# A change to a kernel

A Trainium2 kernel in raw Bass. Each change is traced through the code before it is run; then its result is given, and at the end why.

## The inputs

From the reference program:

~~~python
D_MODEL = 1024
BATCH = 1
SEQ = 256
DEPTH = 1
GRID_W = 64
MEM_LEN = 256
MEM_HEADS = 4
MEM_HEAD_DIM = 128
HEAD_DIM = 64
NA_HEADS = 8
NA_WIN_ROWS = 8
NA_WIN_COLS = 16
DIL_GROUPS = ((128, 1), (512, 4), (2048, 16))
DIL_HEADS_PER_GROUP = 4
DIL_HEADS = DIL_HEADS_PER_GROUP * len(DIL_GROUPS)
DIL_BLOCK = 128
T5_BUCKETS = 32
T5_MAX_DIST = 1024
N_EXPERTS = 32
TOP_K = 4
D_FF = D_MODEL
SWIGLU_ALPHA = 1.702
SWIGLU_LIMIT = 7.0
MOE_BLOCK = 128
RMS_EPS = 1e-6
NEG_INF = -1e30
N_BRANCH = 3
WIDTH_A = NA_HEADS * HEAD_DIM
WIDTH_B = DIL_HEADS * HEAD_DIM
WIDTH_B_OUT = DIL_HEADS_PER_GROUP * HEAD_DIM
WIDTH_C = MEM_HEADS * MEM_HEAD_DIM
IN_COLS = 3 * WIDTH_A + 3 * WIDTH_B + WIDTH_C + N_BRANCH * D_MODEL
kernel_name = "hybrid_gated_na_dilated_mem_moe_encoder"
_drawn_inputs = setup_inputs
def setup_inputs(seed: int = 0) -> dict:
    key = jax.random.key(seed)
    ks = jax.random.split(key, 24)
    f32 = jnp.float32
    nrm = lambda k, shape, s: jax.random.normal(k, shape, f32) * s
    L = DEPTH
    return {
        "x": nrm(ks[0], (BATCH, SEQ, D_MODEL), 1.0),
        "mem": nrm(ks[1], (BATCH, MEM_LEN, D_MODEL), 1.0),
        "attn_norm_g": 1.0 + nrm(ks[2], (L, D_MODEL), 0.02),
        "mem_norm_g": 1.0 + nrm(ks[3], (L, D_MODEL), 0.02),
        "w_in": nrm(ks[4], (L, D_MODEL, IN_COLS), D_MODEL ** -0.5),
        "w_mem_kv": nrm(ks[5], (L, D_MODEL, 2 * WIDTH_C), D_MODEL ** -0.5),
        "na_rpb": nrm(ks[6], (L, NA_HEADS, 2 * NA_WIN_ROWS - 1, 2 * NA_WIN_COLS - 1), 0.2),
        "t5_rel_bias": nrm(ks[7], (T5_BUCKETS, DIL_HEADS), 0.2),
        "w_branch_a": nrm(ks[8], (L, WIDTH_A, D_MODEL), WIDTH_A ** -0.5),
        "w_branch_b": nrm(ks[9], (L, WIDTH_B_OUT, D_MODEL), WIDTH_B_OUT ** -0.5),
        "w_branch_c": nrm(ks[10], (L, WIDTH_C, D_MODEL), WIDTH_C ** -0.5),
        "w_out": nrm(ks[11], (L, D_MODEL, D_MODEL), D_MODEL ** -0.5),
        "ffn_norm_g": 1.0 + nrm(ks[12], (L, D_MODEL), 0.02),
        "router_w": nrm(ks[13], (L, D_MODEL, N_EXPERTS), D_MODEL ** -0.5),
        "router_b": nrm(ks[14], (L, N_EXPERTS), 0.01),
        "expert_w_gate_up": nrm(ks[15], (L, N_EXPERTS, D_MODEL, 2 * D_FF), D_MODEL ** -0.5),
        "expert_b_gate_up": nrm(ks[16], (L, N_EXPERTS, 2 * D_FF), 0.02),
        "expert_w_down": nrm(ks[17], (L, N_EXPERTS, D_FF, D_MODEL), D_FF ** -0.5),
        "expert_b_down": nrm(ks[18], (L, N_EXPERTS, D_MODEL), 0.02),
        "final_norm_g": 1.0 + nrm(ks[19], (D_MODEL,), 0.02),
    }
def setup_inputs(seed=0):
    import zlib
    import numpy as np
    out = dict(_drawn_inputs(seed))
    spreads = {}
    factors = {'mem_norm_g': 5.021,
     'expert_b_gate_up': 5.124,
     'expert_b_down': 5.932,
     'final_norm_g': 8.055,
     'na_rpb': 2.867,
     't5_rel_bias': 6.426,
     'router_b': 3.416}
    for name, (base, spread) in spreads.items():
        noise = np.random.default_rng([zlib.crc32(name.encode()), seed]).standard_normal(out[name].shape)
        drawn = base * np.exp(spread * noise) if base else spread * noise
        out[name] = __import__('jax').numpy.asarray(drawn.astype(out[name].dtype))
    for name, factor in factors.items():
        out[name] = (out[name] * factor).astype(out[name].dtype)
    return out
~~~

## The kernel

This version passes the check below. Parts that the changes do not touch are left out, as marked.

~~~python
import math
from contextlib import ExitStack
import numpy as np
# ... lines 4 to 9 stand in the diff
AX_X = mybir.AxisListType.X
P = 128
D = 1024
KC = D // P
S = 256
T = S // P
MEM = 256
GRID_W, WIN_COLS, WIN_ROWS = 64, 16, 8
NA_HEADS, HD = 8, 64
DIL = (1, 4, 16)
DIL_WINDOW = (128, 512, 2048)
GROUP_HEADS = 4
DIL_HEADS = GROUP_HEADS * len(DIL)
MEM_HEADS, MEM_HD = 4, 128
T5_BUCKETS, T5_MAX_DIST = 32, 1024
EXPERTS, TOP_K = 32, 4
ALPHA, LIMIT, EPS = 1.702, 7.0, 1e-6
NEG = -1e30
SENTINEL = -3e38
REPLACED = -3.2e38
NO_SLOT = 4096.0
# ... lines 31 to 38 stand in the diff
IMG = 3 * P
SLOTS_W = 256
FRONT = ([("mem", i) for i in range(4)] + [("in", i) for i in (15, 16)] + [("in", i) for i in range(15)]
         + [("in", i) for i in range(17, 21)] + [("branch_a", 0), ("branch_a", 1)]
         + [("in", i) for i in range(25, 29)] + [("branch_c", 0), ("branch_c", 1)]
         + [("in", i) for i in range(21, 25)] + [("branch_b", 0)] + [("out", i) for i in range(4)])
NF = len(FRONT)
# ... lines 46 to 55 stand in the diff
           15: MEM_HD ** -0.5, 16: MEM_HD ** -0.5}
GATE_BRANCH = {**{i: (0, i - 17) for i in range(17, 21)}, **{i: (1, i - 25) for i in range(25, 29)},
               **{i: (0, i - 21) for i in range(21, 25)}}
def image_rows(u):
    kind, j, g = UNITS[u]
    return 2 * j if kind == "A" else NA_HEADS + g * GROUP_HEADS + 2 * j
def unit_blocks(u):
    kind, j, g = UNITS[u]
    if kind == "A":
# ... lines 65 to 70 stand in the diff
    w_in = t["w_in"].rearrange("l (k p) c -> (l p) k c", p=P)
    w_mem = t["w_mem_kv"].rearrange("l (k p) c -> (l p) k c", p=P)
    w_out = t["w_out"].rearrange("l (k p) c -> (l p) k c", p=P)
    w_br = {b: t[f"w_{b}"].rearrange("l (k p) c -> (l p) k c", p=P) for b in ("branch_a", "branch_b", "branch_c")}
# ... lines 75 to 77 left out
    na_rows = t["na_rows"]
    t5_scratch = nc.dram_tensor("t5_scratch", [DIL_HEADS, REL], F32, kind="Internal").ap()
    with ExitStack() as ctx:
        def sb(name, shape, dt=F32):
# ... lines 82 to 90 stand in the diff
        na_mask = sb("na_mask", [P, GRID_W])
        g_rows = sb("g_rows", [3 * KC, P])
        g_cols = sb("g_cols", [P, 4 * KC])
# ... lines 94 to 115 stand in the diff
            if len(dims) == 3:
                return flat.rearrange("p (a b c) -> p a b c", a=dims[0], b=dims[1])
# ... lines 118 to 136 stand in the diff
            place[0] += int(np.prod(dims))
            return area(at, *dims)
        brow = moe(2 * D)
        b_dn = moe(D)[0:EXPERTS, :]
        final_g = moe(D)
        iota = moe(D)
# ... lines 143 to 147 left out
        aT = moe(4, P)
# ... lines 149 to 152 left out
        keys = moe(T, EXPERTS + 4)
        okeys = moe(T, EXPERTS)
        count, extra, ends = moe(EXPERTS), moe(EXPERTS), moe(EXPERTS)
        tmp_a, tmp_b = moe(T, EXPERTS), moe(T, EXPERTS)
        ends_le = moe(MAX_OVERFLOW, EXPERTS)
# ... lines 158 to 174 stand in the diff
        chunk_used = sem("chunk_used")
        gcols_ps, gcols_ok = sem("gcols_ps"), sem("gcols_ok")
        t5_ps, t5_copied = sem("t5_ps"), sem("t5_copied")
# ... lines 178 to 186 stand in the diff
        front_evac = sem("front_evac")
        scores_ready, scores_drained = sem("scores_ready"), sem("scores_drained")
        max_ready, exp_done, probs_ready = sem("max_ready"), sem("exp_done"), sem("probs_ready")
        probs_turned, pT_dve, pT_act = sem("probs_turned"), sem("pT_dve"), sem("pT_act")
        pv_done, out_evac = sem("pv_done"), sem("out_evac")
        merged_ready = sem("merged_ready")
        x1_ready = sem("x1_ready")
        router_ps, top_ready = sem("router_ps"), sem("top_ready")
        mask_ready, rank_ps, wsel_ready = sem("mask_ready"), sem("rank_ps"), sem("wsel_ready")
        wT_ps, wT_ok = sem("wT_ps"), sem("wT_ok")
        routed = sem("routed")
        P_ready, gathered, XT_ready = sem("P_ready"), sem("gathered"), sem("XT_ready")
        PW_ready, WT_ps, WT_ready = sem("PW_ready"), sem("WT_ps"), sem("WT_ready")
        gate_ready, gu_drained, sig_ready = sem("gate_ready"), sem("gu_drained"), sem("sig_ready")
        prod_ready, act_ready = sem("prod_ready"), sem("act_ready")
        aT_ps, aT_ready, y_ready, scattered = sem("aT_ps"), sem("aT_ready"), sem("y_ready"), sem("scattered")
        final_ready = sem("final_ready")
        dve_chain = sem("dve_chain")
        eps_ready = sem("eps_ready")
        block = ctx.enter_context(nc.Block())
# ... lines 207 to 213 stand in the diff
            dims = [list(d) for d in ap.ap]
            return bass.AP(ap.tensor, ap.offset, dims[:axis] + [[0, n]] + dims[axis:])
        def reversed_tiles(ap):
            dims = [list(d) for d in ap.ap]
            step, n = dims[-1]
            return bass.AP(ap.tensor, ap.offset + (P - 1) * step, dims[:-1] + [[P * step, n // P], [-step, P]])
        @block.sync
        def _(sp):
            sp.dma_start(mem_raw, t["mem"].rearrange("b (t p) d -> (b p) t d", p=P)).then_inc(mem_in, 16)
            sp.dma_start(ident[:], t["ident"]).then_inc(first_in, 16)
            sp.dma_start(g_rows[:], t["g_rows"]).then_inc(first_in, 16)
            for i in range(NF):
                if i == 1:
                    sp.dma_start(x[:], t["x"].rearrange("b (t p) d -> (b p) t d", p=P)).then_inc(x_in, 16)
                    sp.dma_start(t5_in[0:T5_BUCKETS, :], t["t5_rel_bias"]).then_inc(t5_in_done, 16)
                    sp.dma_start(t5_in[T5_BUCKETS:T5_BUCKETS + 3, :], t["group_of_head"]).then_inc(t5_in_done, 16)
                    sp.dma_start(onehot[:], t["bucket_onehot"]).then_inc(t5_in_done, 16)
                if i >= FRONT_RING:
                    sp.wait_ge(chunk_used, i - FRONT_RING + 1)
                kind, n = FRONT[i]
                dst = ring[:, i % FRONT_RING, :]
                if kind in ("mem", "in", "out"):
                    src = {"mem": w_mem, "in": w_in, "out": w_out}[kind][:, :, n * SLOTS_W:(n + 1) * SLOTS_W]
                    dst = dst.rearrange("p (k c) -> p k c", k=KC)
                elif kind == "branch_b":
                    src, dst = w_br[kind], dst.rearrange("p (k c) -> p k c", k=2)
# ... lines 240 to 250 stand in the diff
                        src = w_gu[bass.ds(e, 1), :, j, :].rearrange("o p c -> (o p) c")
                        dst = ring[:, r, :]
                    else:
                        src = w_dn[bass.ds(e, 1), :, 2 * (j - KC):2 * (j - KC) + 2, :].rearrange("o p k c -> (o p) k c")
                        dst = ring[:, r, :].rearrange("p (k c) -> p k c", k=2)
                    sp.dma_start(dst, src).then_inc(landed[r], 16)
            def first_lap(n):
                def wait_for(j):
                    c = EXPERT_CHUNKS * n + j
# ... lines 260 to 276 stand in the diff
                        sp.wait_ge(chunk_used, it * (4 * EXPERT_CHUNKS) + (NF + EXPERT_CHUNKS * q + j - RING + 1))
                    load_expert(it * 4 + q, it * 4 + q, EXPERT_CHUNKS * q, q % 2, wait_for)
            sp.wait_ge(routed, 1)
            n_over = sp.value_load(ovf[0:1, MAX_OVERFLOW:MAX_OVERFLOW + 1], min_val=0, max_val=MAX_OVERFLOW)
            with sp.If(0 < n_over):
                with sp.Fori(0, MAX_OVERFLOW) as b:
                    with sp.If(b < n_over):
                        e_b = sp.value_load(ovf[0:1, bass.ds(b, 1)], min_val=0, max_val=EXPERTS - 1)
                        def wait_for(j):
                            sp.wait_ge(chunk_used, b * EXPERT_CHUNKS + (NF + EXPERT_CHUNKS * (EXPERTS - 1) + j + 1))
                        load_expert(e_b, b + EXPERTS, 0, 0, wait_for)
            sp.wait_ge(final_ready, 1)
            sp.dma_start(t["out"].rearrange("b (t p) d -> (b p) t d", p=P), final).then_inc(out_saved, 16)
            sp.wait_ge(out_saved, 16)
        @block.gpsimd
# ... lines 292 to 317 stand in the diff
            last.then_inc(normed, 1)
        @block.tensor
        def _(pe):
            def mm(out, lhsT, rhs, start, stop, **kw):
                return nc.tensor.matmul(out, lhsT, rhs, start=start, stop=stop, **kw)
            def turn(src, m, first_bank):
                pe.wait_ge(normed, m + 1)
                for k in range(KC):
# ... lines 326 to 328 left out
                    if k % 2:
                        last.then_inc(turned, 1)
            pe.wait_ge(first_in, 32)
            nc.tensor.transpose(ps[:, 6, 0:3 * KC], g_rows[:], ident[0:3 * KC, 0:3 * KC]).then_inc(gcols_ps, 1)
            turn(mem_n, 0, 0)
            def head_scores(u):
                kind, j, g = UNITS[u]
                pe.wait_ge(front_evac, {"C": 6, "A": 12, "B": 21}[kind])
# ... lines 337 to 344 stand in the diff
                        if kind == "C":
                            h = 2 * j + hh
                            last = mm(out, qkT[:, 20 + h, tt * P:(tt + 1) * P], mkT[:, h, :], True, True)
                        else:
                            qb, kb, _ = unit_blocks(u)
                            rows = slice(64 * hh, 64 * hh + 64)
                            last = mm(out, qkT[rows, qb, tt * P:(tt + 1) * P], qkT[rows, kb, :], True, True)
                last.then_inc(scores_ready, 1)
            def turn_probs(u):
                pe.wait_ge(probs_ready, u + 1)
                if u == 0:
                    pe.wait_ge(t5_copied, 1)
# ... lines 357 to 365 left out
            def attend(u):
# ... lines 367 to 372 left out
                for kt in range(T):
                    for hh in range(2):
# ... lines 375 to 377 left out
                        _, _, vc = unit_blocks(u)
# ... lines 379 to 386 left out
                last.then_inc(pv_done, 1)
            def turn_x1(s):
                pe.wait_ge(front_evac, OUT0 + s + 1)
                for k in range(2):
                    for tt in range(T):
                        last = nc.tensor.transpose(ps[:, 2 + s, k * S + tt * P:k * S + (tt + 1) * P],
                                                   x[:, tt, (2 * s + k) * P:(2 * s + k + 1) * P], ident[:])
                last.then_inc(x1_turned, 1)
            def router_part(s):
                pe.wait_ge(x1T_dve if s % 2 else x1T_act, s // 2 + 1)
# ... lines 397 to 412 stand in the diff
                chunk = ring[:, i % FRONT_RING, :]
                prev_y = i and FRONT[i - 1][0].startswith("branch")
# ... lines 415 to 442 stand in the diff
                    first = {"branch_a": 0, "branch_c": 20, "branch_b": 8}[kind]
                    halves, kc = (2, 2) if kind == "branch_b" else (1, 4)
                    chunk = chunk.rearrange("p (k h c) -> p k h c", k=kc, h=halves)
                    for half in range(halves):
                        for tt in range(T):
# ... lines 448 to 454 stand in the diff
                    s = STEP_AFTER[i]
                    if s < NU:
                        head_scores(s)
                    if 0 <= s - TURN_LAG < NU:
# ... lines 459 to 461 left out
                if kind == "branch_b":
                    for half in range(2):
                        pe.wait_ge(merged_ready, half + 1)
                        for k in range(4 * half, 4 * half + 4):
# ... lines 466 to 468 left out
                            if k % 2:
                                last.then_inc(turned, 1)
            turn_x1(3)
            pe.wait_ge(consts_in, 80)
# ... lines 473 to 485 left out
            mm(ps[:, 7, 64:64 + EXPERTS], ones[:], mask[:, 1, :], False, True).then_inc(rank_ps, 1)
# ... lines 487 to 499 left out
            def expert(n, c, fills, wt_slot, bias_slot, bias_fill, xt, xt_fill, gather):
                def slot(j):
                    return ring_slot(c + j)
                def chunk_landed(j):
                    pe.wait_ge(landed[slot(j)], (fills + ((c + j) // RING + 1 + front_fills(slot(j)))) * 16)
                pe.wait_ge(brow_in[bias_slot], bias_fill)
# ... lines 506 to 510 left out
                for k in range(KC):
# ... lines 512 to 516 left out
                    last.then_inc(chunk_used, 1)
# ... lines 518 to 532 left out
                for j in range(KC, EXPERT_CHUNKS):
# ... lines 534 to 540 left out
                    last.then_inc(chunk_used, 1)
# ... lines 542 to 550 left out
            pe.wait_ge(late_in, 48)
# ... lines 552 to 587 left out
        def _(act):
            def square_sums(src, junk, m, before=None):
                for tt in range(T):
                    last = nc.scalar.activation(junk[:, tt, :], src[:, tt, :], ACT.Square, accum_out=sumsq[:, m, tt:tt + 1])
                last.then_inc(sq_done, 1)
# ... lines 593 to 615 stand in the diff
                act.wait_ge(max_ready, o + 1)
                for hh in range(2):
                    for tt in range(T):
                        p = scores[:, u % 4, hh, tt, :]
                        last = nc.scalar.activation(p, p, ACT.Exp, bias=neg_max[:, o, 2 * hh + tt:2 * hh + tt + 1],
# ... lines 621 to 628 stand in the diff
                        act.wait_ge(t5_saved, 16)
                    src = ps[:, i % 2, :].rearrange("p (t c) -> p t c", t=2)
                    if kind == "mem":
                        if n < 2:
                            e = nc.scalar.copy(mkT[:, 2 * n:2 * n + 2, :], src)
# ... lines 634 to 638 left out
                    elif n in QKT:
                        e = nc.scalar.mul(qkT[:, QKT[n]:QKT[n] + 2, :], src, Q_SCALE.get(n, 1.0))
                    elif n in V_COL:
                        e = nc.scalar.copy(v[:, :, V_COL[n]:V_COL[n] + 256], src)
                    else:
# ... lines 644 to 649 stand in the diff
                    if 0 <= u < NU:
                        act.wait_ge(probs_turned, u + 1)
                        if u >= 2:
                            act.wait_ge(pv_done, u - 1)
                        nc.scalar.copy(pT[:, u % 2, 1], ps[:, 7, :].rearrange("p (k q) -> p k q", k=2)).then_inc(pT_act, 1)
# ... lines 655 to 659 left out
                    if 0 <= u < NU and u == last_unit_of(OUTPUT_OF[u]):
                        kind_u, j, g = UNITS[u]
                        o = OUTPUT_OF[u]
                        act.wait_ge(pv_done, u + 1)
                        if kind_u == "C":
                            e = nc.scalar.copy(qkT[:, 20 + 2 * j:22 + 2 * j, :],
                                               ps[:, 4 + o % 2, :].rearrange("p (h q) -> p h q", h=2))
                        else:
# ... lines 668 to 674 stand in the diff
                    if c:
                        act.wait_ge(square_parts, c)
                    for tt in range(T):
                        last = nc.scalar.activation(sq_tmp[:, tt, :], x[:, tt, c * SLOTS_W:(c + 1) * SLOTS_W], ACT.Square,
# ... lines 679 to 689 left out
            nc.scalar.activation(rstd[:, 2, :], sumsq[:, 2, :], ACT.Sqrt, scale=1.0 / D, bias=eps[:, 0:1]).then_inc(std_ready, 1)
# ... lines 691 to 703 left out
            def expert(n, wt_slot, gathered_next):
                act.wait_ge(WT_ps, n + 2)
                nc.scalar.copy(WT[:, wt_slot, :], ps[:, 3, 0:S]).then_inc(WT_ready, 1)
# ... lines 707 to 709 left out
                act.wait_ge(chunk_used, NF + EXPERT_CHUNKS * (n + 1))
                nc.scalar.copy(y_sb, ps[:, 3, :]).then_inc(y_ready, 1)
# ... lines 712 to 725 left out
        def _(dve):
            vec = nc.vector
            links = [0]
            def link(i):
                links[0] += 1
                i.then_inc(dve_chain, 1)
                dve.wait_ge(dve_chain, links[0])
            def normalise(src, dst, m):
                dve.wait_ge(std_ready, m + 1)
                link(vec.reciprocal(rstd[:, m, :], rstd[:, m, :]))
# ... lines 736 to 751 stand in the diff
            vec.tensor_copy(g_cols[:, 0:3 * KC], ps[:, 6, 0:3 * KC]).then_inc(gcols_ok, 1)
# ... lines 753 to 760 stand in the diff
                if kind.startswith("branch"):
                    dve.wait_ge(chunk_used, i + 1)
                    dve.wait_ge(front_evac, i)
                    for half in range(2 if kind == "branch_b" else 1):
# ... lines 765 to 770 left out
                        else:
                            link(vec.tensor_tensor(g, g, y, ALU.mult))
                            last = vec.tensor_tensor(m, m, g, ALU.add)
                            if kind == "branch_b":
                                last.then_inc(merged_ready, 1)
                    if kind == "branch_b":
                        dve.wait_ge(merged_ready, 2)
                        last = vec.memset(b_tmp[:], 0.0)
                    last.then_inc(front_evac, 1)
                if kind == "out":
                    dve.wait_ge(chunk_used, i + 1)
# ... lines 782 to 784 left out
                    if n in (1, 3):
                        if n == 3:
                            dve.wait_ge(front_evac, NF)
# ... lines 788 to 796 left out
                if i in STEP_AFTER:
                    s = STEP_AFTER[i]
                    if s < NU:
                        kind_u, j, g = UNITS[s]
                        dve.wait_ge(scores_ready, s + 1)
# ... lines 802 to 810 stand in the diff
                            src = ps[:, 2:4, tt * S:(tt + 1) * S]
                            dst = scores[:, s % 4, :, tt, :]
                            if kind_u == "C":
                                last = vec.tensor_copy(dst, src)
                            else:
                                last = vec.tensor_tensor(dst, src, image[:, b, :, P - P * tt:P - P * tt + S], ALU.add)
                        last.then_inc(scores_drained, 1)
                        dve.wait_ge(scores_drained, s + 1)
# ... lines 819 to 821 left out
                        if s == last_unit_of(o):
# ... lines 823 to 825 left out
                            vec.tensor_scalar(neg_max[:, o, :], row_max[:, s, :], -1.0, None, ALU.mult).then_inc(max_ready, 1)
                    u = s - TURN_LAG
                    if 0 <= u < NU:
                        dve.wait_ge(probs_turned, u + 1)
                        if u >= 2:
                            dve.wait_ge(pv_done, u - 1)
                        vec.tensor_copy(pT[:, u % 2, 0], ps[:, 6, :].rearrange("p (k q) -> p k q", k=2)).then_inc(pT_dve, 1)
                    if s < NU and s == last_unit_of(OUTPUT_OF[s]):
# ... lines 834 to 840 left out
                        link(vec.reciprocal(inv_sum[:, o, :], total))
                        for w in range(NU):
                            if OUTPUT_OF[w] == o:
# ... lines 844 to 850 stand in the diff
            dve.wait_ge(std_ready, 3)
            vec.reciprocal(rstd[:, 2, :], rstd[:, 2, :]).then_inc(rstd_ready, 1)
            dve.wait_ge(parts_ps, 1)
            vec.tensor_copy(router_parts, ps[:, 6, 0:S]).then_inc(parts_in, 1)
# ... lines 855 to 861 left out
            vec.tensor_scalar(neg_top, top8[:, :, 0], -1.0, None, ALU.mult).then_inc(top_ready, 1)
# ... lines 863 to 871 left out
            vec.tensor_tensor(w_sel, prob_m, bcast(w_inv, 2, EXPERTS), ALU.mult).then_inc(wsel_ready, 1)
# ... lines 873 to 885 left out
            dve.wait_ge(late_in, 48)
            gather_matrix(0, BLK, iota[:, 0:BLK])
            keys_at[1] = slice(1, 2)
            gather_matrix(BLK, BLK, iota[:, 0:BLK]).then_inc(P_ready, 1)
            dve.wait_ge(wT_ps, 1)
            vec.tensor_copy(wT_sel, ps[0:EXPERTS, 1, 0:S]).then_inc(wT_ok, 1)
# ... lines 892 to 906 left out
            vec.tensor_copy(ovf[:, MAX_OVERFLOW:], ends[:, EXPERTS - 1:EXPERTS]).then_inc(routed, 1)
            def expert(n, key_tile, slots, e):
# ... lines 909 to 913 left out
                dve.wait_ge(chunk_used, NF + EXPERT_CHUNKS * n + KC)
# ... lines 915 to 918 left out
                vec.scalar_tensor_tensor(up_c, up_c, 1.0, gate_c, ALU.add, ALU.mult).then_inc(prod_ready, 1)
                dve.wait_ge(prod_ready, n + 1)
                dve.wait_ge(sig_ready, n + 1)
                vec.tensor_tensor(sig, up_c, sig, ALU.mult).then_inc(act_ready, 1)
                dve.wait_ge(aT_ps, n + 1)
                vec.tensor_copy(aT, ps[:, 2, :].rearrange("p (f s) -> p f s", f=4)).then_inc(aT_ready, 1)
# ... lines 925 to 936 left out
            with dve.If(0 < n_over):
                with dve.Fori(0, MAX_OVERFLOW) as b:
                    with dve.If(b < n_over):
# ... lines 940 to 943 left out
                        gather_matrix(0, BLK, slots).then_inc(P_ready, 1)
# ... lines 945 to 965 left out
def constants():
    rel = np.arange(REL) - (S - 1)
    onehot = np.zeros((T5_BUCKETS + 3, REL), np.float32)
    onehot[t5_bucket(rel), np.arange(REL)] = 1.0
# ... lines 970 to 978 left out
    na_mask = np.tile(np.where(ok, 0.0, NEG).astype(np.float32), (P // GRID_W, 1))[::-1].copy()
# ... lines 980 to 984 left out
def kernel(**inputs):
# ... lines 986 to 992 left out
    rows = np.zeros((NA_HEADS, REL), rpb.dtype)
# ... lines 994 to 1004 left out
~~~

## The check

Each version is built for the chip and then run in the instruction-level simulator with its race detector on. The run must end, and the outputs must be finite and agree with the reference within bounds. A version can fail by a data race, a semaphore race, a deadlock, NaN or inf, wrong values, a read of memory that it has not written, or a refusal by the build. The simulator fills memory that was never written with NaN and refuses most reads of bytes that still belong to an earlier tile.

## Change 1, to the kernel above

~~~diff
--- before.py
+++ after.py
@@ -4,6 +4,7 @@
 import concourse.bass as bass
 from concourse import mybir
 F32 = mybir.dt.float32
+F32R = mybir.dt.float32r
 I32 = mybir.dt.int32
 ALU = mybir.AluOpType
 ACT = mybir.ActivationFunctionType
@@ -31,8 +32,12 @@
 BLK = 64
 CHUNK = 2048
 RING = 16
-FRONT_RING = 10
-SCORE_SLOTS = 2
+FRONT_RING = 6
+SPLIT_SLOT = 6
+SCORE_SLOT = 10
+FRONT_SLOT = 12
+FRONT_WORK = 19200
+IMAGES = 3
 EXPERT_CHUNKS = 12
 MAX_OVERFLOW = S * TOP_K // BLK
 REL = 2 * S
@@ -46,10 +51,14 @@
 OUT0 = NF - 4
 UNITS = [("C", 0, 0), ("C", 1, 0)] + [("A", j, 0) for j in range(4)] + [("B", j, g) for j in range(2) for g in range(3)]
 NU = len(UNITS)
+SPLITS = [i for i, (kind, _) in enumerate(FRONT) if kind in ("mem", "in", "out")]
 OUTPUT_OF = [0, 1, 2, 3, 4, 5, 6, 6, 6, 7, 7, 7]
 TURN_LAG, PV_LAG = 3, 4
 STEP_AFTER = {6: 0, 7: 1, 11: 2, 12: 3, 13: 4, 14: 5, 20: 6, 21: 7, 22: 8, 23: 9, 24: 10, 27: 11, 28: 12, 29: 13,
               30: 14, 31: 15}
+T5_STORE_AFTER = 11
+STEP_SLOT = {s: i for i, s in STEP_AFTER.items()}
+IMAGE_AFTER = {u: 9 if u < 2 + IMAGES else STEP_SLOT[u - IMAGES] + FRONT_RING for u in range(2, NU)}
 QKT = {0: 0, 1: 2, 2: 4, 3: 6, 6: 8, 7: 10, 8: 12, 9: 14, 10: 16, 11: 18, 15: 20, 16: 22}
 V_COL = {4: 0, 5: 256, 12: 512, 13: 768, 14: 1024}
 Q_SCALE = {0: HD ** -0.5, 1: HD ** -0.5, 6: HD ** -0.5, 7: HD ** -0.5, 8: HD ** -0.5,
@@ -65,6 +74,8 @@
         return j, 4 + j, 128 * j
     b = g * 2 + j
     return 8 + b, 14 + b, 512 + 128 * b
+def split_parts(h, w):
+    return ((h[0], w[0]), (h[1], w[0]), (h[0], w[1]))
 def last_unit_of(o):
     return max(u for u in range(NU) if OUTPUT_OF[u] == o)
 def build(nc, t):
@@ -82,9 +93,6 @@
             return ctx.enter_context(nc.sbuf_tensor(name, shape, dt))
         def sem(name):
             return ctx.enter_context(nc.semaphore(name))
-        FRONT0, MOE0 = (FRONT_RING + SCORE_SLOTS) * CHUNK, RING * CHUNK
-        arena = sb("arena", [P, FRONT0 + 20480])
-        ring = arena[:, 0:RING * CHUNK].rearrange("p (r c) -> p r c", r=RING)
         ident = sb("ident", [P, P])
         earlier = sb("earlier", [P, P])
         ones = sb("ones", [P, P])
@@ -94,22 +102,28 @@
         eps = sb("eps", [P, 1])
         x = sb("x_tokens", [P, T, D])
         xn = sb("x_normed", [P, T, D])
-        hT = sb("h_T", [P, KC, S])
+        hHL = sb("h_T_parts", [P, 2, KC, S], F32R)
+        h_at = nc.sbuf_base - 2 * KC * S * 4
         rw = sb("router_w_sb", [P, KC, EXPERTS])
         rb = sb("router_b_sb", [P, EXPERTS])
         stack4 = sb("stack4", [P, EXPERTS])
         sumsq = sb("sumsq", [P, 4, T])
         rstd = sb("rstd", [P, 4, T])
-        onehot = sb("onehot", [T5_BUCKETS + 3, REL])
-        t5_in = sb("t5_in", [T5_BUCKETS + 3, DIL_HEADS])
         row_max = sb("row_max", [P, NU, 4])
         neg_max = sb("neg_max", [P, 8, 4])
         exp_sum = sb("exp_sum", [P, NU, 4])
         inv_sum = sb("inv_sum", [P, 8, 4])
+        ovf = sb("ovf", [P, MAX_OVERFLOW + 1], I32)
         b_tmp = sb("b_tmp", [P, 2, 4])
+        base = -(-nc.sbuf_base // 64) * 64
+        FRONT0, MOE0 = FRONT_SLOT * CHUNK, RING * CHUNK
+        arena = nc.alloc_sbuf_tensor_at("arena", [P, FRONT0 + FRONT_WORK], F32, offset=base)
+        ring = arena[:, 0:RING * CHUNK].rearrange("p (r c) -> p r c", r=RING)
+        def split_at(name, at, *dims):
+            return nc.alloc_sbuf_tensor_at(name, [P, *dims], F32R, offset=base + 4 * at)
         def area(off, *dims):
             n = int(np.prod(dims))
-            assert off + n <= FRONT0 + 20480
+            assert off + n <= FRONT0 + FRONT_WORK
             flat = arena[:, off:off + n]
             if len(dims) == 2:
                 return flat.rearrange("p (a b) -> p a b", a=dims[0])
@@ -118,19 +132,23 @@
             if len(dims) == 4:
                 return flat.rearrange("p (a b c d) -> p a b c d", a=dims[0], b=dims[1], c=dims[2])
             return flat
-        image = area(FRONT0, 4, 2, IMG)
-        pT = area(FRONT0 + 3072, 2, 2, 2, S)
-        qkT = area(FRONT0 + 5120, 24, S)
-        v = area(FRONT0 + 11264, T, 1280)
-        mkT = area(FRONT0 + 13824, MEM_HEADS, MEM)
-        mv = area(FRONT0 + 14848, T, MEM_HEADS * MEM_HD)
-        gates = area(FRONT0 + 15872, 2, T, D)
-        mem_raw = area(FRONT0 + 3072, T, D)
-        mem_n = area(FRONT0 + 15872, T, D)
-        t5_rows = area(FRONT0 + 15872, REL)[0:DIL_HEADS, :]
-        mT = area(FRONT0 + 15872 + 2048, KC, MEM)
-        scores = ring[:, FRONT_RING:FRONT_RING + SCORE_SLOTS, :].rearrange("p a (b h t k) -> p (a b) h t k", b=2, h=2, t=2)
-        XT = hT[:].rearrange("p k s -> p (k s)").rearrange("p (b k s) -> p b k s", b=2, k=KC)
+        image = area(FRONT0, IMAGES, 2, IMG)
+        pT = area(FRONT0 + 2304, 2, 2, 2, S)
+        qkT = area(FRONT0 + 4352, 24, S)
+        v = area(FRONT0 + 10496, T, 1280)
+        mkT = area(FRONT0 + 13056, MEM_HEADS, MEM)
+        mv = area(FRONT0 + 14080, T, MEM_HEADS * MEM_HD)
+        gates = area(FRONT0 + 15104, 2, T, D)
+        onehot = area(FRONT0 + 10496, REL)[0:T5_BUCKETS + 3, :]
+        t5_in = area(FRONT0 + 11008, DIL_HEADS)[0:T5_BUCKETS + 3, :]
+        mem_raw = area(FRONT0 + 2304, T, D)
+        mem_n = area(FRONT0 + 15104, T, D)
+        t5_rows = area(FRONT0 + 15104, REL)[0:DIL_HEADS, :]
+        hT = area(FRONT0 + 15104 + 2048, KC, S)
+        scores = ring[:, SCORE_SLOT:FRONT_SLOT, :].rearrange("p a (b h t k) -> p (a b) h t k", b=2, h=2, t=2)
+        wHL = split_at("w_parts", SPLIT_SLOT * CHUNK, 2, 2, CHUNK)
+        mHL = split_at("mem_T_parts", FRONT0 + 4352, 2, KC, MEM)
+        XT = nc.alloc_sbuf_tensor_at("gathered_T", [P, 2, KC, 2 * BLK], F32, offset=h_at)
         place = [MOE0]
         def moe(*dims):
             at = place[0]
@@ -158,17 +176,16 @@
         ovf_f = moe(MAX_OVERFLOW)
         wT_sel = moe(S)[0:EXPERTS, :]
         router_parts = moe(S)
-        sq_tmp = moe(T, SLOTS_W)
+        sq_tmp = aT.rearrange("p f s -> p (f s)").rearrange("p (t c) -> p t c", t=T)
         part_sums = moe(T, 4)
         final = xn[:]
-        ovf = sb("ovf", [P, MAX_OVERFLOW + 1], I32)
         ps = ctx.enter_context(nc.psum_tensor("ps", [P, 8, 512], F32))
         landed = [sem(f"landed{i}") for i in range(RING)]
         first_in, t5_in_done, consts_in = sem("first_in"), sem("t5_in_done"), sem("consts_in")
         mem_in = sem("mem_in")
         x_in = sem("x_in")
         t5_saved = sem("t5_saved")
-        image_in = [sem(f"image_in{i}") for i in range(4)]
+        image_in = [sem(f"image_in{i}") for i in range(IMAGES)]
         late_in = sem("late_in")
         brow_in = [sem(f"brow_in{i}") for i in range(2)]
         out_saved = sem("out_saved")
@@ -178,9 +195,11 @@
         rstd_ready, x1T_act, x1T_dve, parts_ps, parts_in, square_parts = (
             sem("rstd_ready"), sem("x1T_act"), sem("x1T_dve"), sem("parts_ps"), sem("parts_in"), sem("square_parts"))
         x1_turned = sem("x1_turned")
+        high_ready, low_ready = sem("high_ready"), sem("low_ready")
+        act_chain = sem("act_chain")
         normed = sem("normed")
         turned = sem("turned")
-        hT_act, hT_dve = sem("hT_act"), sem("hT_dve")
+        hT_act, h_split = sem("hT_act"), sem("h_split")
         sums_ready = sem("sums_ready")
         sq_done, std_ready = sem("sq_done"), sem("std_ready")
         probs_exp = sem("probs_exp")
@@ -207,7 +226,7 @@
         def front_landed(eng, i):
             eng.wait_ge(landed[i % FRONT_RING], 16 * (i // FRONT_RING + 1))
         def ring_slot(c):
-            return (c + NF % FRONT_RING) % RING
+            return (c + SCORE_SLOT) % RING
         def front_fills(r):
             return len(range(r, NF, FRONT_RING)) if r < FRONT_RING else 0
         def bcast(ap, axis, n):
@@ -240,11 +259,24 @@
                 else:
                     src, dst = w_br[kind][:, :, n * 512:(n + 1) * 512], dst.rearrange("p (k c) -> p k c", k=4)
                 sp.dma_start(dst, src).then_inc(landed[i % FRONT_RING], 16)
-            def load_expert(e, n, c, bias_slot, wait_for, bias_before=0):
+                if i == T5_STORE_AFTER:
+                    sp.wait_ge(t5_copied, 1)
+                    sp.dma_start(t5_scratch, t5_rows).then_inc(t5_saved, 16)
+                    sp.wait_ge(t5_saved, 16)
+                for u in range(2, NU):
+                    if i != IMAGE_AFTER[u]:
+                        continue
+                    if u - 2 >= IMAGES:
+                        sp.wait_ge(scores_drained, u - IMAGES + 1)
+                    row = image_rows(u)
+                    rows, row = (na_rows, row) if row < NA_HEADS else (t5_scratch, row - NA_HEADS)
+                    sp.dma_start(image[:, (u - 2) % IMAGES], bass.AP(rows.tensor, row * REL, [[1, P], [REL, 2], [1, IMG]])
+                                 ).then_inc(image_in[(u - 2) % IMAGES], 16)
+            def load_expert(e, n, c, bias_slot, wait_for):
                 for j in range(EXPERT_CHUNKS):
                     r = ring_slot(c + j)
                     wait_for(j)
-                    if j == bias_before:
+                    if j == 0:
                         sp.dma_start(brow[64 * bias_slot:64 * bias_slot + 1, :], b_gu[0, bass.ds(e, 1), :]
                                      ).then_inc(brow_in[bias_slot], 16)
                     if j < KC:
@@ -260,17 +292,21 @@
                     r = ring_slot(c)
                     if j == 0 and n >= 2:
                         sp.wait_ge(chunk_used, NF + EXPERT_CHUNKS * (n - 2) + 1)
-                    if c == FRONT_RING - 2:
-                        sp.wait_ge(pv_done, NU)
-                        sp.wait_ge(merged_ready, 2)
-                        sp.wait_ge(chunk_used, OUT0)
                     if c >= RING:
                         sp.wait_ge(chunk_used, NF + c - RING + 1)
                     elif r < FRONT_RING:
                         sp.wait_ge(chunk_used, max(i for i in range(NF) if i % FRONT_RING == r) + 1)
+                    elif r < SCORE_SLOT:
+                        sp.wait_ge(chunk_used, NF)
                 return wait_for
+            sp.wait_ge(pv_done, NU)
+            sp.wait_ge(merged_ready, 2)
+            sp.wait_ge(chunk_used, OUT0)
+            sp.dma_start(b_dn, t["expert_b_down"].rearrange("l e c -> (l e) c")).then_inc(late_in, 16)
+            sp.dma_start(final_g, bass.AP(t["final_norm_g"].tensor, 0, [[0, P], [1, D]])).then_inc(late_in, 16)
+            sp.dma_start(iota, bass.AP(t["iota"].tensor, 0, [[0, P], [1, D]])).then_inc(late_in, 16)
             for e in range(4):
-                load_expert(e, e, EXPERT_CHUNKS * e, e % 2, first_lap(e), 0 if e else FRONT_RING - 2)
+                load_expert(e, e, EXPERT_CHUNKS * e, e % 2, first_lap(e))
             with sp.Fori(1, EXPERTS // 4) as it:
                 for q in range(4):
                     def wait_for(j):
@@ -292,26 +328,15 @@
         def _(pool):
             pool.wait_ge(mem_in, 16)
             pool.dma_start(na_mask[:], t["na_mask"]).then_inc(consts_in, 16)
-            pool.wait_ge(t5_copied, 1)
-            pool.dma_start(t5_scratch, t5_rows).then_inc(t5_saved, 16)
-            pool.wait_ge(t5_saved, 16)
-            for u in range(2, NU):
-                i = u - 2
-                if i >= 4:
-                    pool.wait_ge(scores_drained, u - 3)
-                row = image_rows(u)
-                rows, row = (na_rows, row) if row < NA_HEADS else (t5_scratch, row - NA_HEADS)
-                pool.dma_start(image[:, i % 4], bass.AP(rows.tensor, row * REL, [[1, P], [REL, 2], [1, IMG]])
-                               ).then_inc(image_in[i % 4], 16)
             pool.dma_start(earlier[:], t["earlier"]).then_inc(consts_in, 16)
             pool.dma_start(stack4[:], t["stack4"]).then_inc(consts_in, 16)
             pool.dma_start(rw[:], t["router_w"].rearrange("l (k p) e -> (l p) k e", p=P)).then_inc(consts_in, 16)
             pool.dma_start(rb[:], bass.AP(t["router_b"].tensor, 0, [[0, P], [1, EXPERTS]])).then_inc(consts_in, 16)
-            pool.wait_ge(merged_ready, 2)
-            pool.wait_ge(chunk_used, OUT0)
-            pool.dma_start(b_dn, t["expert_b_down"].rearrange("l e c -> (l e) c")).then_inc(late_in, 16)
-            pool.dma_start(final_g, bass.AP(t["final_norm_g"].tensor, 0, [[0, P], [1, D]])).then_inc(late_in, 16)
-            pool.dma_start(iota, bass.AP(t["iota"].tensor, 0, [[0, P], [1, D]])).then_inc(late_in, 16)
+            for m, i in enumerate(SPLITS):
+                front_landed(pool, i)
+                pool.wait_ge(high_ready, m + 1)
+                nc.gpsimd.tensor_tensor(wHL[:, m % 2, 1, :], ring[:, i % FRONT_RING, :], wHL[:, m % 2, 0, :].bitcast(F32),
+                                        ALU.subtract).then_inc(low_ready, 1)
             pool.wait_ge(rstd_ready, 1)
             for tt in range(T):
                 last = nc.gpsimd.tensor_scalar(xn[:, tt, :], x[:, tt, :], rstd[:, 2, tt:tt + 1], None, ALU.mult)
@@ -337,8 +362,7 @@
                 if u:
                     pe.wait_ge(scores_drained, u)
                 else:
-                    pe.wait_ge(hT_act, 8)
-                    pe.wait_ge(hT_dve, 8)
+                    pe.wait_ge(h_split, 8)
                 for tt in range(T):
                     for hh in range(2):
                         out = ps[:, 2 + hh, tt * S:(tt + 1) * S]
@@ -397,16 +421,24 @@
                 for k in range(2):
                     last = mm(ps[32 * s:32 * s + EXPERTS, 6, 0:S], rw[:, 2 * s + k, :], x1T[:, 2 * s + k, :], k == 0, k == 1)
                 return last
+            def products(i, w, h, weights_out):
+                for b in range(2):
+                    for k in range(KC):
+                        for a, (ha, wa) in enumerate(split_parts((0, 1), (0, 1))):
+                            if weights_out:
+                                lhsT, rhs = w[:, wa, k, b * P:(b + 1) * P], h[:, ha, k, :]
+                            else:
+                                lhsT, rhs = h[:, ha, k, b * P:(b + 1) * P], w[:, wa, k, :]
+                            last = mm(ps[:, i % 2, b * S:(b + 1) * S], lhsT, rhs, k == 0 and a == 0, k == KC - 1 and a == 2)
+                last.then_inc(chunk_used, 1)
             for i, (kind, n) in enumerate(FRONT):
                 if i == 0:
-                    pe.wait_ge(hT_act, 4)
-                    pe.wait_ge(hT_dve, 4)
-                if i == 2:
+                    pe.wait_ge(h_split, 4)
+                if i == 1:
                     pe.wait_ge(gcols_ok, 1)
                     turn(xn, 1, 4)
                 if i == 4:
-                    pe.wait_ge(hT_act, 8)
-                    pe.wait_ge(hT_dve, 8)
+                    pe.wait_ge(h_split, 8)
                     pe.wait_ge(t5_in_done, 48)
                     mm(ps[0:DIL_HEADS, 7, :], t5_in[:], onehot[:], True, True).then_inc(t5_ps, 1)
                 front_landed(pe, i)
@@ -415,28 +447,17 @@
                 if kind in ("mem", "in"):
                     if i >= 2:
                         pe.wait_ge(front_evac, i if prev_y else i - 1)
-                    chunk = chunk.rearrange("p (k c) -> p k c", k=KC)
-                    src = mT if kind == "mem" else hT
-                    if (kind == "mem" and n < 2) or (kind == "in" and n in QKT):
-                        for b in range(2):
-                            for k in range(KC):
-                                last = mm(ps[:, i % 2, b * S:(b + 1) * S], chunk[:, k, b * P:(b + 1) * P], src[:, k, :],
-                                          k == 0, k == KC - 1)
-                    else:
-                        for tt in range(T):
-                            for k in range(KC):
-                                last = mm(ps[:, i % 2, tt * S:(tt + 1) * S], src[:, k, tt * P:(tt + 1) * P], chunk[:, k, :],
-                                          k == 0, k == KC - 1)
+                    m = SPLITS.index(i)
+                    pe.wait_ge(low_ready, m + 1)
+                    products(i, wHL[:, m % 2].rearrange("p a (k c) -> p a k c", k=KC), mHL if kind == "mem" else hHL,
+                             (kind == "mem" and n < 2) or (kind == "in" and n in QKT))
                 elif kind == "out":
                     if i == OUT0:
-                        pe.wait_ge(hT_act, 12)
-                        pe.wait_ge(hT_dve, 12)
+                        pe.wait_ge(h_split, 12)
                     pe.wait_ge(front_evac, i if prev_y else i - 1)
-                    chunk = chunk.rearrange("p (k c) -> p k c", k=KC)
-                    for tt in range(T):
-                        for k in range(KC):
-                            last = mm(ps[:, i % 2, tt * S:(tt + 1) * S], hT[:, k, tt * P:(tt + 1) * P], chunk[:, k, :],
-                                      k == 0, k == KC - 1)
+                    m = SPLITS.index(i)
+                    pe.wait_ge(low_ready, m + 1)
+                    products(i, wHL[:, m % 2].rearrange("p a (k c) -> p a k c", k=KC), hHL, False)
                 else:
                     pe.wait_ge(front_evac, i)
                     pe.wait_ge(out_evac, {"branch_a": 6, "branch_c": 2, "branch_b": 8}[kind])
@@ -448,7 +469,8 @@
                             for k in range(kc):
                                 last = mm(ps[:, 2 * half + tt, :], qkT[:, first + k, tt * P:(tt + 1) * P],
                                           chunk[:, k, half, :], k == 0, k == kc - 1)
-                last.then_inc(chunk_used, 1)
+                if kind.startswith("branch"):
+                    last.then_inc(chunk_used, 1)
                 if i > OUT0:
                     turn_x1(i - OUT0 - 1)
                 if i in STEP_AFTER:
@@ -593,23 +615,37 @@
                 act.wait_ge(sq_done, (m if before is None else before - 1) + 1)
                 nc.scalar.activation(rstd[:, m, :], sumsq[:, m, :], ACT.Sqrt, scale=1.0 / D, bias=eps[:, 0:1]
                                      ).then_inc(std_ready, 1)
-            def hT_evac(dst, turn_no, gain):
-                for k in (2, 3, 6, 7):
+            links = [0]
+            def hT_evac(parts, turn_no, gain):
+                for k in (2, 6):
                     act.wait_ge(turned, 4 * turn_no + k // 2 + 1)
-                    bank = {0: 0, 1: 4, 2: 4, 3: 2}[turn_no] + k // 2
-                    src = ps[:, bank, (k % 2) * S:(k % 2 + 1) * S]
-                    if gain is None:
-                        i = nc.scalar.copy(dst[:, k, :], src)
-                    else:
-                        i = nc.scalar.mul(dst[:, k, :], src, g_cols[:, gain * KC + k:gain * KC + k + 1])
-                    i.then_inc(hT_act, 1)
+                    if turn_no and k == 2:
+                        act.wait_ge(h_split, 4 * turn_no)
+                    for kk in (k, k + 1):
+                        src = ps[:, {0: 0, 1: 4, 2: 4}[turn_no] + k // 2, (kk % 2) * S:(kk % 2 + 1) * S]
+                        if gain is None:
+                            last = nc.scalar.copy(hT[:, kk, :], src)
+                        else:
+                            last = nc.scalar.mul(hT[:, kk, :], src, g_cols[:, gain * KC + kk:gain * KC + kk + 1])
+                    last.then_inc(act_chain, 1)
+                    links[0] += 1
+                    act.wait_ge(act_chain, links[0])
+                    nc.scalar.copy(parts[:, 0, k:k + 2, :], hT[:, k:k + 2, :]).then_inc(hT_act, 1)
+            def high_part(m):
+                i = SPLITS[m]
+                front_landed(act, i)
+                if m >= 2:
+                    act.wait_ge(chunk_used, SPLITS[m - 2] + 1)
+                nc.scalar.copy(wHL[:, m % 2, 0, :], ring[:, i % FRONT_RING, :]).then_inc(high_ready, 1)
             act.wait_ge(eps_ready, 1)
             act.wait_ge(mem_in, 16)
             square_sums(mem_raw, mem_n, 0)
+            high_part(0)
             act.wait_ge(x_in, 16)
             square_sums(x, xn, 1)
             act.wait_ge(gcols_ok, 1)
-            hT_evac(mT, 0, 0)
+            hT_evac(mHL, 0, 0)
+            high_part(1)
             def exps(u):
                 kind, j, g = UNITS[u]
                 o = OUTPUT_OF[u]
@@ -621,8 +657,10 @@
                                                     accum_out=exp_sum[:, u, 2 * hh + tt:2 * hh + tt + 1])
                 last.then_inc(exp_done, 1)
             for i, (kind, n) in enumerate(FRONT):
-                if i == 2:
-                    hT_evac(hT, 1, 1)
+                if i == 1:
+                    hT_evac(hHL, 1, 1)
+                if i in SPLITS and SPLITS.index(i) + 2 < len(SPLITS):
+                    high_part(SPLITS.index(i) + 2)
                 if kind in ("mem", "in"):
                     act.wait_ge(chunk_used, i + 1)
                     if kind == "in" and n in GATE_BRANCH:
@@ -644,6 +682,8 @@
                         buf, c = GATE_BRANCH[n]
                         e = nc.scalar.activation(gates[:, buf, :, c * 256:(c + 1) * 256], src, ACT.Sigmoid)
                     e.then_inc(front_evac, 1)
+                if kind == "branch_b":
+                    hT_evac(hHL, 2, None)
                 if i in STEP_AFTER:
                     s = STEP_AFTER[i]
                     u = s - TURN_LAG
@@ -668,7 +708,6 @@
                             e = nc.scalar.copy(qkT[:, j + (8 if kind_u == "B" else 0), :].rearrange("p (t q) -> p t q", t=T),
                                                reversed_tiles(ps[:, 4 + o % 2, 0:S]))
                         e.then_inc(out_evac, 1)
-            hT_evac(hT, 2, None)
             for c in range(4):
                 if c < 3:
                     act.wait_ge(front_evac, OUT0 + c + 1)
@@ -736,16 +775,23 @@
                 for tt in range(T):
                     last = vec.tensor_scalar(dst[:, tt, :], src[:, tt, :], rstd[:, m, tt:tt + 1], None, ALU.mult)
                 last.then_inc(normed, 1)
-            def hT_evac(dst, turn_no, gain):
-                for k in (0, 1, 4, 5):
-                    dve.wait_ge(turned, 4 * turn_no + k // 2 + 1)
-                    bank = {0: 0, 1: 4, 2: 4, 3: 2}[turn_no] + k // 2
-                    src = ps[:, bank, (k % 2) * S:(k % 2 + 1) * S]
-                    if gain is None:
-                        i = vec.tensor_copy(dst[:, k, :], src)
+            def hT_evac(parts, turn_no, gain):
+                for k in (0, 2, 4, 6):
+                    if k % 4 == 0:
+                        dve.wait_ge(turned, 4 * turn_no + k // 2 + 1)
+                        for kk in (k, k + 1):
+                            src = ps[:, {0: 0, 1: 4, 2: 4}[turn_no] + k // 2, (kk % 2) * S:(kk % 2 + 1) * S]
+                            if gain is None:
+                                last = vec.tensor_copy(hT[:, kk, :], src)
+                            else:
+                                last = vec.tensor_scalar(hT[:, kk, :], src, g_cols[:, gain * KC + kk:gain * KC + kk + 1], None,
+                                                         ALU.mult)
+                        link(last)
+                        link(vec.tensor_copy(parts[:, 0, k:k + 2, :], hT[:, k:k + 2, :]))
                     else:
-                        i = vec.tensor_scalar(dst[:, k, :], src, g_cols[:, gain * KC + k:gain * KC + k + 1], None, ALU.mult)
-                    i.then_inc(hT_dve, 1)
+                        dve.wait_ge(hT_act, 2 * turn_no + (k + 2) // 4)
+                    vec.tensor_tensor(parts[:, 1, k:k + 2, :], hT[:, k:k + 2, :], parts[:, 0, k:k + 2, :].bitcast(F32),
+                                      ALU.subtract).then_inc(h_split, 1)
             vec.memset(eps[:], EPS).then_inc(eps_ready, 1)
             link(vec.memset(ones[:], 1.0))
             dve.wait_ge(gcols_ps, 1)
@@ -753,8 +799,8 @@
             normalise(mem_raw, mem_n, 0)
             normalise(x, xn, 1)
             dve.wait_ge(gcols_ok, 1)
-            hT_evac(mT, 0, 0)
-            hT_evac(hT, 1, 1)
+            hT_evac(mHL, 0, 0)
+            hT_evac(hHL, 1, 1)
             dve.wait_ge(t5_ps, 1)
             vec.tensor_copy(t5_rows, ps[0:DIL_HEADS, 7, :]).then_inc(t5_copied, 1)
             for i, (kind, n) in enumerate(FRONT):
@@ -802,9 +848,10 @@
                         if s >= 4:
                             dve.wait_ge(probs_turned, s - 3)
                         if kind_u != "C":
-                            b = (s - 2) % 4
-                            dve.wait_ge(image_in[b], 16 * ((s - 2) // 4 + 1))
+                            b = (s - 2) % IMAGES
+                            dve.wait_ge(image_in[b], 16 * ((s - 2) // IMAGES + 1))
                             if kind_u == "A":
+                                dve.wait_ge(consts_in, 80)
                                 im = image[:, b].rearrange("p h (r c) -> p (h r) c", c=GRID_W)
                                 link(vec.tensor_tensor(im, im, bcast(na_mask[:], 1, 2 * IMG // GRID_W), ALU.add))
                         for tt in range(T):
@@ -844,7 +891,7 @@
                                 p = scores[:, w % 4].rearrange("p h t k -> p (h t) k")
                                 vec.tensor_tensor(p, p, bcast(inv_sum[:, o, :], 2, S), ALU.mult).then_inc(probs_ready, 1)
                 if kind == "branch_b":
-                    hT_evac(hT, 2, None)
+                    hT_evac(hHL, 2, None)
             link(vec.memset(logits[:, :, EXPERTS:], SENTINEL))
             link(vec.memset(keys[:, :, EXPERTS:], -NO_SLOT))
             vec.memset(b_tmp[:], 0.0).then_inc(gu_drained, 1)
~~~

### Trace

1. The hunks, in order.
- F32R is added.
- FRONT_RING goes 10 to 6, wHL takes slots 6-9, scores slots 10-11, and the front work area starts at slot 12.
- SPLITS, STEP_SLOT, IMAGE_AFTER and split_parts are new.
- hT moves into the arena; hHL is new and XT aliases it. The arena is placed last at `base`, ovf earlier.
- The work area is re-laid: image gets 3 slots, onehot and t5_in sit in v, mHL sits in qkT.
- sq_tmp reuses aT.
- Semaphores high_ready, low_ready, act_chain and h_split are new; hT_dve goes.
- ring_slot changes; the t5 store, image loads and late loads move from Pool to SP.
- Pool computes low parts; PE runs three-term products; ACT and DVE evacuate in split form.
- DVE gains a consts_in wait.

2. Space, in bytes per partition. The small tensors up to g_cols make 2432 and eps 4. x and xn make 16384, hHL 16384, rw 1024, rb and stack4 256. sumsq, rstd, row_max, neg_max, exp_sum and inv_sum make 704, ovf 68, b_tmp 32. The sum is 37288, rounded to 37312. The arena is (24576+19200)*4 = 175104. Total 212416, against about 208 KiB, the usable size the Trainium skill gives. It fits by about 400, and rounding each small tensor to 64 adds about 216. The MoE area shrinks to 11008 words; its full sum cannot be formed from the visible lines.

3. Layout at FRONT0: image 0-2304, pT 2304-4352, qkT 4352-10496, v 10496-13056, mkT to 14080, mv to 15104, gates 15104-19200, hT 17152-19200. mHL takes 4352-8448, under qkT blocks 0-15. Does ACT write qkT while PE reads mHL? i=4 and 5 write blocks 20-23 (from 9472). Block 0 is written at i=6 after `act.wait_ge(chunk_used, i + 1)` = 7, past mem product 3. onehot and t5_in lie in v; v is first written at i=10, and the t5 matmul precedes i=4's product on PE, whose matmuls complete in order. No clash.

4. hT lies under gates buffer 1. Turn-1 hT is read by DVE until h_split 8; ACT writes buffer 1 from i=27 behind chunk_used 28, past PE's h_split wait. Turn-2 writes come at i=37, after branch_c consumed buffer 1. Whether the merged sum lives there is in left-out lines 765-770; branch_a and branch_b share buffer 0, and the visible code does not place the sum in buffer 1.

5. The split, turn 0. DVE k=0: waits turned 1, writes hT 0-1, `link(last)`, links the high copy, subtracts, h_split 1. k=2 waits hT_act 1; ACT sends that after act_chain separates its hT write from its high copy. k=6 waits hT_act 2; h_split ends at 4. Turn 1 ends at 8, turn 2 at 12, matching PE's waits 4, 8, 12. Can ACT overwrite hT 2-3 before DVE read them? `act.wait_ge(h_split, 4 * turn_no)` answers that. DVE overwrites only pairs it read itself, and the waits of its later `link` calls cover those reads.

6. wHL pair m%2. SPLITS has 37 entries: 0-24, then 27-30, 33-36, 38-41. `high_part(m)` waits chunk_used SPLITS[m-2]+1, so m=2 waits 1, m=25 (i=27) waits 24, m=36 (i=41) waits 40. Pool waits high_ready m+1, thus inherits this, and PE waits low_ready m+1. SP refills a ring slot after chunk_used i-5, reached only after ACT and Pool read it. Branch chunks skip the split and keep their own inc. Pool touches SBUF only and PE sees F32R producers on both operands; the operands are legal.

7. Start-up cycle? ACT's i=0 high_part(2) needs chunk_used 1; PE's i=0 needs h_split 4 and low_ready 1, both preceding. PE turns xn at i==1 into banks 4-7 after product 0; ACT's turn-1 evacuation is also at i==1. PE's i=1 product needs low_ready 2, from high_part(1) before the loop. Bank 6 is released by gcols_ok; bank 7's t5 matmul follows h_split 8. Banks 0-3 of turn 0 are drained before product 0, by h_split 4. No circle.

8. SP now blocks inside its load loop; does that stall ACT? At i=11 it waits t5_copied, which needs PE only to i=4. IMAGE_AFTER: u=2,3,4 at 9; u=5..8 at 17, 18, 19, 20; u=9,10,11 at 26, 27, 28. Unit 5 is scored at slot 14 with its image loaded at SP's 17: that load needs chunk_used 12 and scores_drained 3 (unit 2, slot 11), both before slot 14. Unit 8: drained 6, unit 5, available once 17 is issued. Unit 9 (slot 23): SP's 26 needs chunk_used 21 and drained 7 (slot 20). ACT at i=23 wants chunk 27 for m=25, so SP must pass that same wait; drained 7 is earlier. At i=24 it wants chunk 28, behind drained 8 (slot 21). At i=27 it wants 29, behind drained 9 (slot 22). Every wait points backward.

9. image_in has three semaphores: unit 11 gives slot 0, wait 16*(9//3+1)=64, with loads u=2,5,8,11 each gated by scores_drained u-2. The removed Pool sequence had ordered t5_saved before t5_scratch reads; SP keeps it, and u=6 reads at 18. na_mask is covered by the new consts_in 80, five DMAs.

10. Expert ring: slot (c+10)%16. c=0-5 uses slots 10-15, guarded by pv_done 12, merged_ready 2 and chunk_used 38. c=6-11 uses slots 0-5, guarded by chunk_used 37-42. c=12-15 overwrites wHL behind chunk_used 42. front_fills is 7 for slots 0-5, zero elsewhere, which matches the loads. Each Fori trip moves 48 chunks, a multiple of 16. The overflow lap reuses slots 10-15 and 0-5; its wait at b=0 is 42+372+j+1, beyond chunk 368+j. late_in totals 48 and its areas (10240-13312) are dead by then.

11. Turn 2 on ACT moved to i=37, before high_part(35) at i=38, so h_split 12 can be met before out products. hHL's last product 36 finished before those transposes on PE. XT aliases hHL but is written after routing, past all products. sq_tmp is 512 words like aT and written after front_evac 39, itself after h_split 12; aT is used by experts later.

12. Values: the terms are high*high, low*high, high*low; start is set only at k=0,a=0 and stop at k=7,a=2. The two halves share a bank but run one after the other, so the Trainium skill's rule on two open groups is not broken. The dropped low*low term is tiny; the low parts are the rounded residue.

13. Forecast: no fault follows from the visible lines. The riskiest new access is the wHL overwrite, closed by `act.wait_ge(chunk_used, SPLITS[m - 2] + 1)` with high_ready ahead of Pool. Residual doubt lies in the hidden MoE total and the left-out merge lines.

Verdict before the run: it passes the check (chance of passing: 80 in 100).

### Result

The version passed the check.

## Why change 1 passed

A near version failed with a data race:

~~~text
RaceCondition: Single-core race (core 0)
READ(na_mask) without proper synchronization with prior op WRITE(na_mask) that updates consts_in to 16, but this READ only waited on consts_in >= 0. The prior op is SDMA packets on SWDGE queue 0 (qPoolDynamic) engines 0,1,2,3,4,5,6,7,8,9,10,11,12,13,14,15 (#0 on engine 0).
Prior Instruction I-831 :  PL DMACopy wait:S[mem_in]>=16 out=[dt.float32@na_mask_set:[[64, 128], [1, 64]]] in=[dt.float32@in_na_mask_set:[[64, 128], [1, 64]]] queue=qPoolDynamic mode=Copy oob_is_err=True cce_op=AluOpType.bypass single_packet=False ant_dge_precooked=False  update:S[consts_in]+=16
[cut]
~~~

From that version to this one:

~~~diff
--- before.py
+++ after.py
@@ -114,4 +114,5 @@
         exp_sum = sb("exp_sum", [P, NU, 4])
         inv_sum = sb("inv_sum", [P, 8, 4])
+        ovf = sb("ovf", [P, MAX_OVERFLOW + 1], I32)
         b_tmp = sb("b_tmp", [P, 2, 4])
         base = -(-nc.sbuf_base // 64) * 64
@@ -179,5 +180,4 @@
         part_sums = moe(T, 4)
         final = xn[:]
-        ovf = sb("ovf", [P, MAX_OVERFLOW + 1], I32)
         ps = ctx.enter_context(nc.psum_tensor("ps", [P, 8, 512], F32))
         landed = [sem(f"landed{i}") for i in range(RING)]
@@ -852,4 +852,5 @@
                             dve.wait_ge(image_in[b], 16 * ((s - 2) // IMAGES + 1))
                             if kind_u == "A":
+                                dve.wait_ge(consts_in, 80)
                                 im = image[:, b].rearrange("p h (r c) -> p (h r) c", c=GRID_W)
                                 link(vec.tensor_tensor(im, im, bcast(na_mask[:], 1, 2 * IMG // GRID_W), ALU.add))
~~~

The place easiest to break is the DVE read of `na_mask` in `vec.tensor_tensor(im, im, bcast(na_mask[:], ...` for the A units. The Pool queue loads `na_mask`, and change 1 moves the image loads from Pool to SP. The new line `dve.wait_ge(consts_in, 80)` keeps it right. The near version lacks it, and its message names that read of `na_mask` against the Pool `DMACopy` I-831, with "only waited on consts_in >= 0".

Before the change, no `consts_in` wait stood before that read in the printed lines. What likely protected it was `image_in`. Pool issued the image DMAs after the `na_mask` DMA, and the Trainium skill's DMA page says every SWDGE engine's semaphore increment lands after its earlier writes. An image issued from SP is on another queue than the Pool load, and SP has not waited for `consts_in`, so its increment proves nothing about `na_mask`.

The value 80 is a full count by the code: `na_mask`, `earlier`, `stack4`, `rw` and `rb` each add 16. The DMA page says a lower shared count does not show which bytes have landed. These five need only `mem_in`, and Pool issues them before its `SPLITS` loop, so the wait closes no circle.

The trace in hindsight. The forecast was right. Step 9 decided the case in one line: "na_mask is covered by the new consts_in 80, five DMAs", and 5 × 16 = 80. It did not say that the move of the image loads had taken the old cover away, and step 13 named `wHL` as the riskiest access instead.

Step 9 is false in "loads u=2,5,8,11 each gated by scores_drained u-2": `if u - 2 >= IMAGES` leaves u=2 without that wait; u=5, 8 and 11 wait for 3, 6 and 9.

Step 4 rests on left-out merge lines, and step 2 leaves the MoE total unformed. The build settles the MoE total, by the assert in `area`; the pass settles the merge lines for the simulator only; the chip is not run.

To carry over. When loads move from one DMA queue to another, list the data that the same consumer was protected for only by the moved loads' semaphore, and check that each has its own wait for the full count.
